# A change to a kernel

A Trainium2 kernel in raw Bass. Each change is traced through the code before it is run; then its result is given, and at the end why.

## The inputs

From the reference program:

~~~python
D_MODEL = 1024
BATCH = 1
SEQ = 128
DEPTH = 2
DEC_BATCH = 1
DEC_SEQ = 512
PAST_LEN = 128
GRID_W = 64
GLA_HEADS = 4
GLA_DK = 128
GLA_DV = 256
GLA_LOWRANK = 16
GLA_TAU = 16.0
GLA_CHUNK = 64
FNET_GROUPS = 4
FNET_DG = 128
PEER_HEADS = 8
PEER_NKEYS = 128
PEER_DQ = 256
PEER_TOPK = 16
PEER_EXPERTS = PEER_NKEYS * PEER_NKEYS
PEER_BLOCK = 128
ROPE_THETA = 10000.0
EPS = 1e-6
QK_W = GLA_HEADS * GLA_DK
V_W = GLA_HEADS * GLA_DV
F_W = FNET_GROUPS * FNET_DG
IN_W = 2 * QK_W + 2 * V_W + 2 * GLA_LOWRANK + F_W + 2 * D_MODEL
kernel_name = "hybrid_gla_fnet_peer_diffusion_step"
_drawn_inputs = setup_inputs
def setup_inputs(seed: int = 0) -> dict:
    key = jax.random.key(seed)
    ks = jax.random.split(key, 24)
    f32 = jnp.float32
    nrm = lambda k, shape, s: jax.random.normal(k, shape, f32) * s
    D = D_MODEL
    return {
        "x_prompt": nrm(ks[0], (BATCH, SEQ, D), 1.0),
        "x_sample": nrm(ks[1], (DEC_BATCH, DEC_SEQ, D), 1.0),
        "state_gla": nrm(ks[2], (DEC_BATCH, DEPTH, 2, GLA_HEADS, GLA_DK, GLA_DV), 2.0),
        "c": nrm(ks[3], (DEC_BATCH, D), 1.0),
        "c_ctx": nrm(ks[4], (D,), 1.0),
        "w_mod": nrm(ks[5], (DEPTH, D, 6 * D), 0.5 * D ** -0.5),
        "b_mod": nrm(ks[6], (DEPTH, 6 * D), 0.02),
        "norm1": 1.0 + nrm(ks[7], (DEPTH, D), 0.02),
        "w_in": nrm(ks[8], (DEPTH, D, IN_W), D ** -0.5),
        "w_af": nrm(ks[9], (DEPTH, GLA_LOWRANK, QK_W), GLA_LOWRANK ** -0.5),
        "b_af": nrm(ks[10], (DEPTH, QK_W), 0.1),
        "w_ab": nrm(ks[11], (DEPTH, GLA_LOWRANK, QK_W), GLA_LOWRANK ** -0.5),
        "b_ab": nrm(ks[12], (DEPTH, QK_W), 0.1),
        "gla_norm": 1.0 + nrm(ks[13], (DEPTH, V_W), 0.02),
        "w_gla_out": nrm(ks[14], (DEPTH, V_W, D), V_W ** -0.5),
        "w_four_out": nrm(ks[15], (DEPTH, F_W, D), F_W ** -0.5),
        "w_out": nrm(ks[16], (DEPTH, D, D), D ** -0.5),
        "norm2": 1.0 + nrm(ks[17], (DEPTH, D), 0.02),
        "w_query": nrm(ks[18], (DEPTH, D, PEER_HEADS * PEER_DQ), D ** -0.5),
        "sub_keys": nrm(ks[19], (DEPTH, PEER_HEADS, 2, PEER_NKEYS, PEER_DQ // 2), (PEER_DQ // 2) ** -0.5),
        "expert_u": nrm(ks[20], (DEPTH, PEER_EXPERTS, D), D ** -0.5),
        "expert_v": nrm(ks[21], (DEPTH, PEER_EXPERTS, D), 1.0),
        "final_norm": 1.0 + nrm(ks[22], (D,), 0.02),
    }
def setup_inputs(seed=0):
    import zlib
    import numpy as np
    out = dict(_drawn_inputs(seed))
    spreads = {}
    factors = {'state_gla': 2.973, 'gla_norm': 3.782, 'final_norm': 2.822}
    for name, (base, spread) in spreads.items():
        noise = np.random.default_rng([zlib.crc32(name.encode()), seed]).standard_normal(out[name].shape)
        drawn = base * np.exp(spread * noise) if base else spread * noise
        out[name] = __import__('jax').numpy.asarray(drawn.astype(out[name].dtype))
    for name, factor in factors.items():
        out[name] = (out[name] * factor).astype(out[name].dtype)
    return out
~~~

## The kernel

This version passes the check below. Parts that the changes do not touch are left out, as marked.

~~~python
from contextlib import ExitStack
import concourse.bass as bass
import numpy as np
from concourse import mybir
F32 = mybir.dt.float32
F32R = mybir.dt.float32r
U32 = mybir.dt.uint32
ALU = mybir.AluOpType
ACT = mybir.ActivationFunctionType
AX_X = mybir.AxisListType.X
P = 128
D = 1024
KC = D // P
DEPTH = 2
TP, TS = 128, 512
T = TP + TS
NT = T // P
GRID_W = 64
HEADS, DV = 4, 256
# ... lines 20 to 25 left out
PH = 8
NKEYS = 128
TOPK = 16
# ... lines 29 to 37 stand in the diff
Q0, K0, V0 = 0, QK_W, 2 * QK_W
R0 = V0 + V_W
L0 = R0 + V_W
U0 = L0 + 2 * LOWRANK
ZG0 = U0 + F_W
ZF0 = ZG0 + D
# ... lines 44 to 50 stand in the diff
OUT_SLOTS = [4, 5, 0, 1]
HEAD_FILLS = MOD_B
# ... lines 53 to 56 left out
def constants():
# ... lines 58 to 60 left out
    for base in (0, 64):
# ... lines 62 to 67 left out
    tok = np.arange(TS)
    row, col = tok // GRID_W, tok % GRID_W
    for base, pos in ((0, row), (64, col)):
# ... lines 71 to 85 left out
    lat = lat.reshape(4, P, 2, TS).transpose(1, 0, 2, 3).reshape(P, -1)
    ctx = np.stack([np.cos(a), -np.sin(a)], 1).reshape(P, -1) / np.sqrt(TP)
    return c, np.concatenate([lat, ctx], 1).astype(np.float32)
TT_W = 4 * 2 * TS + 2 * TP
# ... lines 90 to 96 stand in the diff
        off = cursor[0] if at is None else at[0]
        t = nc.alloc_sbuf_tensor_at(name, shape, dt, offset=off)
        nxt = (off + n + 31) & ~31
        if at is None:
            cursor[0] = nxt
        else:
            at[0] = nxt
        return t
    cst_at = cursor[0]
    cst = place("cst", [P, C_W])
    xT = place("xT", [P, KC, T])
    hL = place("hL", [P, KC, T], F32R, at=[cursor[0]])
    hT = place("hT", [P, KC, T])
# ... lines 110 to 115 stand in the diff
    rows = place("rows", [80, P])
    cols = place("cols", [P, 80])
    modT = place("modT", [P, 48, 2])
    nscale = place("nscale", [P, 2, KC, 2])
    rs_at = cursor[0]
    rs = place("rs", [P, T])
    base = cursor[0]
# ... lines 123 to 171 left out
        n, at = (KC if i < 3 else GROUPS), ring0 + (i + 1) * KC * WCOLS * 4
# ... lines 173 to 179 left out
        at = ring0 + (number + 1) % SLOTS * KC * WCOLS * 4
# ... lines 181 to 183 left out
    sg.append(place("sg0", [P, T], at=[ring0 + 4 * KC * WCOLS * 4 + 2 * GROUPS * P * 4]))
# ... lines 185 to 206 stand in the diff
    top = place("top", [P, NT, 2, TOPK], at=pq)
    ti = place("ti", [P, NT, 2, TOPK], U32, at=pq)
    tif = place("tif", [P, 2, NT, TOPK], at=pq)
    cand = place("cand", [P, NT, NCAND], at=pq)
# ... lines 211 to 213 left out
    parts = place("parts", [P, 4, NT, TOPK], at=pq)
    place_no = place("place_no", [P, NT, TOPK], at=pq)
    step = place("step", [P, 2, NT, TOPK], at=pq)
    rank_ab = place("rank_ab", [P, 2, NT, TOPK], at=pq)
# ... lines 218 to 243 stand in the diff
    rotT = cst[:, C_ROT:C_ROT + 128]
    iota = cst[:, C_IOTA:C_IOTA + 128]
    cos, sin = cst[:, C_COS:C_COS + TS], cst[:, C_SIN:C_SIN + TS]
    mask = [cst[:, C_MF:C_MF + 128].bitcast(U32), cst[:, C_MB:C_MB + 128].bitcast(U32)]
# ... lines 248 to 254 stand in the diff
            return semaphores[-1]
        def pool_load(name):
            return ctx.enter_context(nc.semaphore(name))
        s_const, s_x, s_rows = sem("const_loaded"), sem("x_loaded"), pool_load("rows_loaded")
# ... lines 259 to 269 stand in the diff
        s_econd, s_cond, s_mod, s_modT = sem("cond_exp"), sem("cond_ready"), sem("mod_mm"), sem("mod_ready")
# ... lines 271 to 277 left out
        s_am, s_a, s_ds, s_st = sem("att_mm"), sem("att_masked"), sem("dstate_mm"), sem("state_step")
# ... lines 279 to 285 left out
        s_wh = [sem(f"weights{i}_high") for i in range(4)]
        s_wl = [sem(f"weights{i}_low") for i in range(4)]
        s_ms, s_owh, s_owl = sem("merged_split"), sem("w_out_high"), sem("w_out_low")
        s_hms, s_os, s_fs = sem("mixer_h_split"), sem("o_split"), sem("fourier_split")
        s_qm, s_qc, s_kt, s_ktc, s_sm, s_sc = (sem("query_mm"), sem("query_copied"), sem("keys_turned"),
# ... lines 291 to 306 stand in the diff
            eng.wait_ge(semaphore, value)
            eng.sem_inc(s_passed, 1)
        for n, semaphore in enumerate(semaphores):
# ... lines 310 to 343 stand in the diff
                    hold(sp, s_qk, it + START)
                    sp.dma_start(slot[0][:, :, 0:P], w_in[l][:, bass.ds(h * P + Q0, P)].rearrange("(c p) n -> p c n", p=P)).then_inc(s_slot[0], 16)
                    sp.dma_start(slot[0][:, :, P:2 * P], w_in[l][:, bass.ds(h * P + K0, P)].rearrange("(c p) n -> p c n", p=P)).then_inc(s_slot[0], 16)
# ... lines 347 to 351 left out
                    sp.dma_start(slot[3][:, :, 0:P], w_in[l][:, bass.ds(h * P + U0, P)].rearrange("(c p) n -> p c n", p=P)).then_inc(s_slot[3], 16)
# ... lines 353 to 357 left out
                with sp.Fori(0, ZC) as z:
                    n = l * ZC + z
                    for i in range(4):
                        hold(sp, s_part[i], n + START)
                        w, c0 = ((w_in, ZG0), (w_in, ZF0), (w_gla_out, 0), (w_four_out, 0))[i]
                        sp.dma_start(wraw[i][:, :, :], w[l][:, bass.ds(z * P + c0, P)].rearrange("(c p) n -> p c n", p=P)).then_inc(s_slot[i], 16)
# ... lines 364 to 371 left out
                hold(sp, s_out, l * OC + (OC - 1) + START)
# ... lines 373 to 404 stand in the diff
            hold(sp, s_y, 32 + START)
        @block.gpsimd
        def _(pool):
# ... lines 408 to 410 left out
            with pool.Fori(0, DEPTH) as l:
# ... lines 412 to 421 left out
                with pool.Fori(0, HEADS) as h:
                    it = l * HEADS + h
                    hold(pool, s_gate, it + START)
                    pool.dma_start(wab[0:LOWRANK, 0, :], w_af[l][:, bass.ds(h * P, P)]).then_inc(s_wab, 16)
                    pool.dma_start(wab[LOWRANK:2 * LOWRANK, 1, :], w_ab[l][:, bass.ds(h * P, P)]).then_inc(s_wab, 16)
# ... lines 427 to 433 left out
                def resolve(h, sides):
# ... lines 435 to 444 left out
                    nc.gpsimd.tensor_tensor(wsel[:, 1:1 + sides, :, bass.ds(h * TOPK, TOPK)], hot[:, 0:sides, :, :, 0],
                                            hot[:, 0:sides, :, :, 1],
                                            ALU.add).then_inc(s_key, 1)
                load_keys(0)
                with pool.Fori(0, PH - 1) as h:
# ... lines 450 to 462 stand in the diff
                return pe.matmul(out, lhsT, rhs, start=first, stop=last)
            def both(big, small, lhsT, rhs, first, last):
                mm(big, lhsT, rhs[:, TP:T], first, last)
# ... lines 466 to 468 left out
            def three(bank, high, low, mov_high, mov_low, first, last_one):
                for q in range(2):
                    mm(ps[bank + q][:, 0:HALF], high, mov_high[:, halves[q]], first, False)
                for q in range(2):
                    mm(ps[bank + q][:, 0:HALF], high, mov_low[:, halves[q]], False, False)
                for q in range(2):
                    ins = mm(ps[bank + q][:, 0:HALF], low, mov_high[:, halves[q]], False, last_one)
                return ins
# ... lines 477 to 483 left out
            pe.transpose(ps[7][:, 0:24], rows0[:, :], ident[0:24, 0:24]).then_inc(s_rowsT, 1)
# ... lines 485 to 496 left out
            with pe.Fori(0, DEPTH) as l:
# ... lines 498 to 504 stand in the diff
                    def turn_row(s):
# ... lines 506 to 513 left out
                    for s in range(SLOTS):
                        pe.wait_ge(s_slot[s], 16 * fills_before(s, l) + 16 * b + 16 + START)
                        pe.wait_ge(s_mr, r0 + s - 1 + START)
                        for k in range(KC):
                            last = mm(ps[4 + s % 2][0:2, 0:WCOLS], scond[:, k, :], slot[s][:, k, :], k == 0, k == KC - 1)
                        last.then_inc(s_mod, 1)
# ... lines 520 to 526 stand in the diff
                    mm(ps[6][0:32, :], wlr[:, k, :], hT[:, k, TP:T], k == 0, k == KC - 1)
                    last = mm(ps[7][0:32, 0:TP], wlr[:, k, :], hT[:, k, 0:TP], k == 0, k == KC - 1)
# ... lines 529 to 536 left out
                def rope_partners(it):
# ... lines 538 to 540 left out
                    mm(ps[2][:, :], rotT, qk[:, 1, TP:T], True, True).then_inc(s_rot, 1)
                def head(h, more):
# ... lines 543 to 568 left out
                    for d in range(2):
                        for t in range(NT):
                            dst = ps[1][:, d * P:(d + 1) * P] if t == 0 else ps[2 * d][:, (t - 1) * P:t * P]
# ... lines 572 to 574 left out
                    for d in range(2):
                        for t in range(NT):
                            dst = ps[5][:, d * P:(d + 1) * P] if t == 0 else ps[4 + 2 * d][:, (t - 1) * P:t * P]
# ... lines 578 to 591 left out
                    for t in range(NT):
                        bank, at = 4 + t // 2, (t % 2) * DV
# ... lines 594 to 607 left out
                    for j in range(2):
                        for t in range(NT):
                            dst = ps[5][:, j * P:(j + 1) * P] if t == 0 else ps[4 + 2 * j][:, (t - 1) * P:t * P]
# ... lines 611 to 698 left out
                queries(0, l * PH, first=True)
                with pe.Fori(0, PH - 1) as h:
                    scores(l * PH + h)
# ... lines 702 to 780 stand in the diff
                for j in range(2):
# ... lines 782 to 789 left out
        def _(act):
            def af(out, in_, fn, **kw):
                return nc.scalar.activation(out, in_, fn, **kw)
            def rstd(before):
# ... lines 794 to 797 left out
                af(rs[:, :], rs[:, :], ACT.Exp, scale=-0.5).then_inc(s_rs, 1)
            def squares(before, chunk_ready=None, after_chunk=None):
                for k in range(KC):
                    if chunk_ready is not None:
                        act.wait_ge(chunk_ready[0], chunk_ready[1] + k + 1 + START)
                    af(hT[:, k, :], xT[:, k, :], ACT.Square).then_inc(s_sq, 1)
# ... lines 804 to 809 left out
            af(scond[:, :, 1], cols0[:, 0:8], ACT.Exp, scale=-1.0).then_inc(s_econd, 1)
            act.wait_ge(s_xc, NT * 2 + START)
            squares(0)
            with act.Fori(0, DEPTH) as l:
                with act.Fori(0, MOD_B) as b:
                    for s in range(SLOTS):
                        act.wait_ge(s_mod, l * (MOD_B * SLOTS) + b * SLOTS + s + 1 + START)
                        act.wait_ge(s_mt, l * MOD_B + b + START)
                        af(mrow[s][:, :], ps[4 + s % 2][0:2, 0:WCOLS], ACT.Copy).then_inc(s_mr, 1)
# ... lines 819 to 916 left out
                def high_out(chunk):
                    if chunk < OC:
                        i = chunk % 4
                        act.wait_ge(s_slot[OUT_SLOTS[i]], 16 * (fills_before(OUT_SLOTS[i], l) + OUT_FILLS[i] + chunk // 4 + 1) + START)
                        af(owH[i][:, :, :], oraw[i][:, :, :], ACT.Copy).then_inc(s_owh, 1)
# ... lines 922 to 924 left out
                def query_copies(it):
# ... lines 926 to 932 left out
                    af(skT[:, :, :], ps[7][:, 0:2 * P], ACT.Copy).then_inc(s_ktc, 1)
                def select_head(it, more):
# ... lines 935 to 938 left out
                    af(sc[:, 4, :, :], ps[6][:, 0:2 * P], ACT.Copy).then_inc(s_sc, 1)
# ... lines 940 to 943 left out
                query_copies(l * PH)
# ... lines 945 to 989 stand in the diff
        def _(dve):
            v = nc.vector
            tt, ts, stt = v.tensor_tensor, v.tensor_scalar, v.scalar_tensor_tensor
# ... lines 993 to 1004 left out
            def norm(before, scale_of, shift_of):
                dve.wait_ge(s_rs, before + 1 + START)
                for first in (0, KC // 2):
                    part = range(first, first + KC // 2)
                    normalise(part)
                    dve.drain()
# ... lines 1011 to 1016 stand in the diff
                t, j = i // 2, i % 2
                v.tensor_copy(xT[:, 4 * j:4 * j + 4, t * P:(t + 1) * P], ps[j][:, :].rearrange("p (a n) -> p a n", a=4)).then_inc(s_xc, 1)
# ... lines 1019 to 1026 left out
            tt(scond[:, :, 1], scond[:, :, 1], cols0[:, 0:8], ALU.mult).then_inc(s_cond, 1)
            with dve.Fori(0, DEPTH) as l:
# ... lines 1029 to 1037 left out
                with dve.Fori(0, MOD_B) as b:
                    dve.wait_ge(s_mt, l * MOD_B + b + 1 + START)
                    tt(modT[:, bass.ds(b * (2 * SLOTS), 2 * SLOTS), :], ps[6][:, 0:4 * SLOTS].rearrange("p (n q) -> p n q", q=2),
# ... lines 1041 to 1047 stand in the diff
                dve.drain()
                modulate(range(KC), lambda k, q: nscale[:, 0, k, q:q + 1], lambda k, q: modT[:, k, q:q + 1])
# ... lines 1050 to 1053 left out
                def head(h, more):
# ... lines 1055 to 1083 left out
                    tt(bx[:, 1, :], tmp[:, 1, :], gx[:, 1, :], ALU.add).then_inc(s_ex, 1)
# ... lines 1085 to 1117 left out
                    for j in range(2):
                        gn = cols[:, bass.ds(h * 2 + (64 + j), 1)]
                        dst = oT[:, bass.ds(h * 2 + j, 1), :].rearrange("p a n -> p (a n)")
# ... lines 1121 to 1142 left out
                def merge(z, more):
# ... lines 1144 to 1158 left out
                    for a in range(2):
                        for q in range(2):
                            half = slice(q * (T // 2), (q + 1) * (T // 2))
# ... lines 1162 to 1179 left out
                for chunk in range(OC):
                    dve.wait_ge(s_out, l * OC + chunk + 1 + START)
                    bank = 2 * (chunk % 4)
                    for a, lo, hi in ((0, 0, TP), (1, TP, T // 2), (1, T // 2, T)):
                        part = ps[bank][:, lo:hi] if hi <= T // 2 else ps[bank + 1][:, 0:T // 2]
# ... lines 1185 to 1189 left out
                def choose(h, more):
# ... lines 1191 to 1230 left out
                    tt(best[:, :, :], best[:, :, :], bsum[:, :].unsqueeze(2).to_broadcast([P, NT, TOPK]), ALU.subtract).then_inc(s_d, 1)
                    v.tensor_copy(parts[:, :, :, :], parts_int[:, :, :, :])
                    dve.wait_ge(s_key, it + START)
# ... lines 1234 to 1260 left out
                    tt(wsel[:, 0, :, bass.ds(h * TOPK, TOPK)], best[:, :, :],
                       bsum[:, :].unsqueeze(2).to_broadcast([P, NT, TOPK]), ALU.mult).then_inc(s_sel, 1)
# ... lines 1263 to 1354 stand in the diff
        return i if d == 0 else 1 - i
# ... lines 1356 to 1381 left out
~~~

## The check

Each version is built for the chip and then run in the instruction-level simulator with its race detector on. The run must end, and the outputs must be finite and agree with the reference within bounds. A version can fail by a data race, a semaphore race, a deadlock, NaN or inf, wrong values, a read of memory that it has not written, or a refusal by the build. The simulator fills memory that was never written with NaN and refuses most reads of bytes that still belong to an earlier tile. The race detector takes semaphore waits and drains, with what follows from them, as order. Queue order serves between TensorE's matmuls and transposes, except in the row-tile case below; on another engine it does not order a compute instruction's write after an earlier compute instruction's read, whatever the distance. It also counts as data races, when nothing orders them, two engines on one PSUM bank and 32-partition quadrant, reads included; two matmuls from different row tiles of one tiling mode into one bank and quadrant; and two Pool instructions in which different Q7 cores both read or both write the same 16 partitions, the cores being counted from each operand's start partition. A wait on an engine's compute instruction covers its earlier compute instructions. Most reads of SBUF or PSUM bytes last written under another tensor's name are refused, padding included.

## Change 1, to the kernel above

~~~diff
--- before.py
+++ after.py
@@ -29,9 +29,11 @@
 WIDE, NARROW = 4, 4
 NWIDE = WIDE * TOPK
 NCAND = NWIDE + (TOPK - WIDE) * NARROW
-EG = 4
-NG = NKEYS // EG
-NB = 8
+EXPERTS = NKEYS * NKEYS
+PICKS = PH * TOPK
+GS = 8
+NG = PICKS // GS
+U_RING, V_RING = 16, 16
 EPS = 1e-6
 ROPE_THETA = 10000.0
 LOWEST = -3.0e38
@@ -44,7 +46,7 @@
 C_ID, C_IOTA, C_ROT, C_COS, C_SIN = 0, 128, 256, 384, 896
 C_MF, C_MB, C_RESET, C_CDSD = 1408, 1536, 1664, 2304
 C_W = 2560
-START = 4
+START = 32
 SLOTS = 6
 WCOLS = 256
 MOD_B = 6 * D // (SLOTS * WCOLS)
@@ -90,7 +92,8 @@
 def build(nc, x_prompt, x_sample, state_gla, c, c_ctx, w_mod, b_mod, norm1, w_in, w_af, b_af, w_ab, b_ab,
           gla_norm, w_gla_out, w_four_out, w_out, norm2, w_query, sub_keys, expert_u, expert_v, final_norm,
           consts, fourier, y_prompt, y_sample, new_state):
-    wd = nc.dram_tensor("expert_weights", [DEPTH, NT, NKEYS, NKEYS, P], F32, kind="Internal").ap()
+    u_rows = expert_u.rearrange("l e d -> (l e) d")
+    v_rows = expert_v.rearrange("l e d -> (l e) d")
     cursor = [nc.sbuf_base + 31 & ~31]
     def place(name, shape, dt=F32, at=None):
         n = int(np.prod(shape[1:])) * 4
@@ -110,6 +113,7 @@
     ones = place("ones", [P, P])
     eps = place("eps", [P, 1])
     one = place("one", [P, 1])
+    lbase = place("lbase", [P, 1])
     rows0 = place("rows0", [24, P])
     cols0 = place("cols0", [P, 24])
     scond = place("scond", [P, KC, 2])
@@ -185,22 +189,10 @@
     sg.append(place("sg1", [P, T], at=[uT_at]))
     assert uT_at + T * 4 <= ring0
     p = [base]
-    wselT = place("wselT", [P, 3, T], at=p)
+    wsel = place("wsel", [P, 3, NT, P], at=p)
+    idx = place("idx", [P, NT, P], U32, at=p)
     pq = [p[0]]
-    wsel = place("wsel", [P, 3, NT, P], at=pq)
-    hotA = place("hotA", [P, 2, NB, P], at=p)
-    hotB = place("hotB", [P, 2, NB, P], at=p)
     qryT = place("qryT", [P, 2, T], at=pq)
-    dg = [cst_at + C_ROT * 4]
-    hot16 = place("hot16", [P, 2, 2, 2 * NB, NKEYS // 8], at=dg)
-    hot8 = place("hot8", [P, 2, 2, 2 * NB, 8], at=dg)
-    low_int = place("low_int", [P, 2, P], U32, at=dg)
-    low_digit = place("low_digit", [P, 2, P], at=dg)
-    assert dg[0] <= cst_at + C_W * 4
-    dg = [rs_at]
-    key_int = place("key_int", [P, 2, P], U32, at=dg)
-    high_int = place("high_int", [P, 2, P], U32, at=dg)
-    high_digit = place("high_digit", [P, 2, P], at=[rs_at])
     skey = place("skey", [P, 2, P], at=pq)
     skT = place("skT", [P, 2, P], at=pq)
     sc = place("sc", [P, NT, 2, P], at=pq)
@@ -218,26 +210,15 @@
     hot = place("hot", [P, 2, NT, TOPK, TOPK], at=pq)
     bsum = place("bsum", [P, NT], at=pq)
     assert pq[0] <= ring0
-    wb = [p[0]]
-    wbuf = [place(f"wbuf{i}", [P, NKEYS, P], at=wb) for i in range(2)]
-    assert wb[0] <= nc.sbuf_usable_end, (wb[0], nc.sbuf_usable_end)
-    e = [base]
-    uH = [place(f"uH{i}", [P, KC, P], F32R, at=e) for i in range(2)]
-    uL = [place(f"uL{i}", [P, KC, P], F32R, at=e) for i in range(2)]
-    gel = [place(f"gel{i}", [P, T], at=e) for i in range(2)]
-    assert e[0] <= p[0]
-    vraw = [place(f"vraw{i}", [P, D], at=e) for i in range(2)]
-    vH = [place(f"vH{i}", [P, D], F32R, at=e) for i in range(EG)]
-    vL = [place(f"vL{i}", [P, D], F32R, at=e) for i in range(EG)]
-    wex = [place(f"wex{i}", [P, T], at=e) for i in range(2)]
-    cH = [place(f"cH{i}", [P, T], F32R, at=e) for i in range(EG)]
-    cL = [place(f"cL{i}", [P, T], F32R, at=e) for i in range(EG)]
-    assert e[0] <= p[0] + NKEYS * P * 4
-    e = [p[0] + NKEYS * P * 4]
-    usb = [place(f"usb{i}", [P, D], at=e) for i in range(EG)]
-    accT = place("accT", [P, KC, T], at=e)
-    hH = place("hH", [P, KC, T], F32R, at=e)
-    assert e[0] <= nc.sbuf_usable_end
+    e = [p[0]]
+    ubuf = [place(f"ubuf{i}", [P, D], at=e) for i in range(U_RING)]
+    vbuf = [place(f"vbuf{i}", [P, D], at=e) for i in range(V_RING)]
+    diag = [place(f"diag{i}", [P, GS, P], at=e) for i in range(2)]
+    araw = [place(f"araw{i}", [P, GS], at=e) for i in range(2)]
+    gel = [place(f"gel{i}", [P, GS], at=e) for i in range(2)]
+    coef = [place(f"coef{i}", [P, GS], at=e) for i in range(2)]
+    onat = place("onat", [P, D], at=e)
+    assert e[0] <= nc.sbuf_usable_end, (e[0], nc.sbuf_usable_end)
     xnat = place("xnat", [P, NT, D], at=[base])
     ynat = place("ynat", [P, NT, D], at=[base])
     ident = cst[:, C_ID:C_ID + 128]
@@ -248,7 +229,8 @@
     reset = cst[:, C_RESET:C_RESET + T]
     cdsd = cst[:, C_CDSD:C_CDSD + 256]
     with ExitStack() as ctx:
-        ps = [ctx.enter_context(nc.psum_tensor(f"bank{i}", [P, 512], F32)) for i in range(8)]
+        pair = [ctx.enter_context(nc.psum_tensor(f"pair{i}", [P, D], F32)) for i in range(4)]
+        ps = [pair[i // 2][:, (i % 2) * 512:(i % 2 + 1) * 512] for i in range(8)]
         semaphores = []
         def sem(name):
             semaphores.append(ctx.enter_context(nc.semaphore(name)))
@@ -259,11 +241,9 @@
         s_slot = [sem(f"slot{i}_loaded") for i in range(SLOTS)]
         s_wlr, s_wab, s_init, s_table = pool_load("wlr_loaded"), pool_load("wab_loaded"), pool_load("states_loaded"), sem("table_loaded")
         s_skey = pool_load("subkeys_loaded")
-        s_u = [sem(f"expert_u{i}_loaded") for i in range(EG)]
-        s_v = [sem(f"expert_v{i}_loaded") for i in range(2)]
-        s_w = [sem(f"expert_w{i}_loaded") for i in range(2)]
+        s_gu = [pool_load(f"u_rows{i}_gathered") for i in range(U_RING)]
+        s_gv = [pool_load(f"v_rows{i}_gathered") for i in range(V_RING)]
         s_new, s_y = sem("new_state_stored"), sem("y_stored")
-        s_wst = [sem(f"weights{i}_stored") for i in range(2)]
         s_set = sem("constants_set")
         s_xt, s_xc = sem("x_turned"), sem("x_copied")
         s_rowsT, s_cols = sem("rows_turned"), sem("cols_ready")
@@ -291,16 +271,14 @@
                                               sem("keys_copied"), sem("score_mm"), sem("scores_copied"))
         s_eq, s_key = sem("rank_onehots"), sem("keys_resolved")
         s_d, s_e, s_sel = sem("best_minus_max"), sem("best_exp"), sem("slots_chosen")
-        s_tm, s_tc = sem("slots_turned"), sem("slots_ready")
         s_tab = sem("tables_loaded")
-        s_digit = sem("digit_onehots")
-        s_hotA, s_hotB, s_wm, s_wc = sem("key1_onehots"), sem("key2_onehots"), sem("weights_mm"), sem("weights_copied")
-        s_utm, s_utc, s_um2, s_gel, s_coef, s_vm2, s_acc, s_x2 = (
-            sem("u_turned"), sem("uT_copied"), sem("expert_a"), sem("gelu_done"), sem("coef_ready"), sem("expert_out"),
-            sem("expert_added"), sem("x_done"))
+        s_idx = sem("experts_chosen")
+        s_xn, s_dot, s_gel, s_coef, s_diag = (sem("x_natural"), sem("dots_done"), sem("gelu_done"), sem("coef_ready"),
+                                            sem("diagonals_ready"))
+        s_pv, s_on2, s_ot, s_xu, s_x2 = (sem("v_rows_added"), sem("expert_out_copied"), sem("expert_out_turned"),
+                                         sem("tile_updated"), sem("x_done"))
         s_yt, s_yc = sem("y_turned"), sem("y_copied")
         s_zero = sem("zeros_set")
-        s_hs, s_ul, s_vh, s_vl = sem("h_split"), sem("uT_split"), sem("v_high"), sem("v_split")
         s_mr, s_mt, s_scf = sem("mod_row_copied"), sem("mod_turned"), sem("scores_used")
         s_passed = sem("waits_passed")
         def hold(eng, semaphore, value):
@@ -310,34 +288,25 @@
             (nc.sync, nc.scalar, nc.vector, nc.tensor)[n % 4].sem_inc(semaphore, START)
         nc.all_engine_barrier()
         block = ctx.enter_context(nc.Block())
-        NWG = T // 4
         ZC, OC = KC, KC
         def wcols_at(w, l, c0):
             return w[l][:, bass.ds(c0, WCOLS)].rearrange("(c p) n -> p c n", p=P)
-        def digit_product(engine, hot, b, a, q):
-            tok = slice(q * NB, (q + 1) * NB)
-            return engine.tensor_tensor(
-                hot[:, q, :, :].rearrange("p n (u v) -> p n u v", v=8),
-                hot16[:, b, a, tok, :].unsqueeze(3).to_broadcast([P, NB, NKEYS // 8, 8]),
-                hot8[:, b, a, tok, :].unsqueeze(2).to_broadcast([P, NB, NKEYS // 8, 8]), ALU.mult)
+        def gathered(ring, layer, n):
+            return 16 * (layer * (NT * PICKS // ring) + n // ring + 1)
         @block.sync
         def _(sp):
             sp.dma_start(cst[:, 0:C_ROT], consts[:, 0:C_ROT]).then_inc(s_const, 16)
+            sp.dma_start(cst[:, C_ROT:C_W], consts[:, C_ROT:C_W]).then_inc(s_tab, 16)
             sp.dma_start(xnat[:, 0, :], x_prompt[0]).then_inc(s_x, 16)
             sp.dma_start(xnat[:, 1:NT, :], x_sample[0].rearrange("(t p) d -> p t d", p=P)).then_inc(s_x, 16)
             with sp.Fori(0, DEPTH) as l:
                 hold(sp, s_x2, l * KC + START)
-                hold(sp, s_vm2, l * (NG * KC) + START)
                 hold(sp, s_out, l * OC + START)
                 hold(sp, s_qm, l * PH + START)
-                for i in range(2):
-                    hold(sp, s_wst[i], l * (WST[i] * 16) + START)
                 with sp.Fori(0, MOD_B) as b:
                     for s in range(SLOTS):
                         hold(sp, s_mod, l * (MOD_B * SLOTS) + b * SLOTS + START)
                         sp.dma_start(slot[s][:, :, :], wcols_at(w_mod, l, b * (SLOTS * WCOLS) + s * WCOLS)).then_inc(s_slot[s], 16)
-                hold(sp, s_wm, l * NWG + START)
-                sp.dma_start(cst[:, C_ROT:C_W], consts[:, C_ROT:C_W]).then_inc(s_tab, 16)
                 hold(sp, s_mod, l * (MOD_B * SLOTS) + MOD_B * SLOTS + START)
                 with sp.Fori(0, HEADS) as h:
                     it = l * HEADS + h
@@ -373,32 +342,6 @@
                 with sp.Fori(0, PH) as h:
                     hold(sp, s_qm, l * PH + h + START)
                     sp.dma_start(slot[0][:, :, :], wcols_at(w_query, l, h * WCOLS)).then_inc(s_slot[0], 16)
-                def load_u(n, g):
-                    hold(sp, s_utm, l * NKEYS + n * EG + (g - EG + 1) + START)
-                    sp.dma_start(usb[g][:, :], expert_u[l][bass.ds((n * EG + g) * P, P), :]).then_inc(s_u[g], 16)
-                for t in range(NT):
-                    if t == NT - 1:
-                        hold(sp, s_wst[1], (l + 1) * (WST[1] * 16) + START)
-                        for g in range(EG):
-                            load_u(0, g)
-                    hold(sp, s_wc, l * NWG + (t + 1) * (P // 4) + START)
-                    sp.dma_start(wd[l][t], wbuf[t % 2][:, :, :]).then_inc(s_wst[t % 2], 16)
-                def load_group(n, more):
-                    i0 = l * NKEYS + n * EG
-                    for g in range(EG):
-                        b = g % 2
-                        hold(sp, s_coef, i0 + g - 1 + START)
-                        sp.dma_start(wex[b][:, :].rearrange("p (t n) -> p t n", n=P),
-                                     wd[l][:, :, bass.ds(n * EG + g, 1), :].rearrange("t j a n -> j t (a n)")).then_inc(s_w[b], 16)
-                        hold(sp, s_vl, i0 + g - 1 + START)
-                        sp.dma_start(vraw[b][:, :], expert_v[l][bass.ds((n * EG + g) * P, P), :]).then_inc(s_v[b], 16)
-                        if more:
-                            load_u(n + 1, g)
-                for i in range(2):
-                    hold(sp, s_wst[i], (l + 1) * (WST[i] * 16) + START)
-                with sp.Fori(0, NG - 1) as n:
-                    load_group(n, True)
-                load_group(NG - 1, False)
             hold(sp, s_yc, NT * 2 + START)
             sp.dma_start(y_prompt[0], ynat[:, 0, :]).then_inc(s_y, 16)
             sp.dma_start(y_sample[0].rearrange("(t p) d -> p t d", p=P), ynat[:, 1:NT, :]).then_inc(s_y, 16)
@@ -450,13 +393,26 @@
                     load_keys(h + 1)
                     resolve(h, 2)
                 resolve(PH - 1, 1)
-                with pool.Fori(0, T // (2 * NB * 2)) as g2:
-                    for b in range(2):
-                        g = l * (T // (2 * NB)) + g2 * 2 + b
-                        hold(pool, s_digit, g + 1 + START)
-                        for q in range(2):
-                            hold(pool, s_wm, g * 4 + (q * 2 - 2) + START)
-                            digit_product(nc.gpsimd, hotB, b, 1, q).then_inc(s_hotB, 1)
+                hold(pool, s_idx, l + 1 + START)
+                def gather_u(n, j):
+                    at = n * GS + j
+                    if j == 0 and n >= U_RING // GS:
+                        hold(pool, s_dot, l * (NT * NG) + n - U_RING // GS + 1 + START)
+                    pool.indirect_dma_start(ubuf[at % U_RING][:, :], None, u_rows, bass.IndirectOffsetOnAxis(
+                        ap=idx[:, at // PICKS, at % PICKS:at % PICKS + 1], axis=0)).then_inc(s_gu[at % U_RING], 16)
+                def gather_v(n, j):
+                    at = n * GS + j
+                    if at >= V_RING:
+                        hold(pool, s_pv, l * (NT * PICKS) + at - V_RING + 1 + START)
+                    pool.indirect_dma_start(vbuf[at % V_RING][:, :], None, v_rows, bass.IndirectOffsetOnAxis(
+                        ap=idx[:, at // PICKS, at % PICKS:at % PICKS + 1], axis=0)).then_inc(s_gv[at % V_RING], 16)
+                for j in range(GS):
+                    gather_u(0, j)
+                for n in range(NT * NG):
+                    for j in range(GS):
+                        if n + 1 < NT * NG:
+                            gather_u(n + 1, j)
+                        gather_v(n, j)
         @block.tensor
         def _(pe):
             def mm(out, lhsT, rhs, first, last):
@@ -498,7 +454,7 @@
                 pe.wait_ge(s_rows, l * 96 + 48 + 96)
                 pe.wait_ge(s_cols, l + 1 + START)
                 pe.transpose(ps[7][:, 0:80], rows[:, :], ident[0:80, 0:80]).then_inc(s_rowsT, 1)
-                pe.wait_ge(s_acc, l * (NG * KC) + START)
+                pe.wait_ge(s_x2, l * KC + START)
                 hold(pe, s_cols, l + 2 + START)
                 with pe.Fori(0, MOD_B) as b:
                     r0 = l * (MOD_B * SLOTS) + b * SLOTS
@@ -520,7 +476,7 @@
                         if s >= 1:
                             turn_row(s - 1)
                     turn_row(SLOTS - 1)
-                pe.wait_ge(s_tab, 16 * l + 16 + START)
+                pe.wait_ge(s_tab, 16 + START)
                 pe.wait_ge(s_wlr, 16 * l + 16)
                 for k in range(KC):
                     pe.wait_ge(s_h, l * (2 * KC) + k + 1 + START)
@@ -702,79 +658,36 @@
                     queries(h + 1, l * PH + h + 1)
                 scores(l * PH + PH - 1)
                 pe.wait_ge(s_sc, l * PH + PH + START)
-                pe.wait_ge(s_sel, l * PH + PH + START)
-                pe.wait_ge(s_key, l * PH + PH + START)
-                for a in range(3):
-                    for t in range(NT):
-                        dst = ps[3][:, a * P:(a + 1) * P] if t == NT - 1 else ps[a][:, t * P:(t + 1) * P]
-                        last = pe.transpose(dst, wsel[:, a, t, :], ident)
-                last.then_inc(s_tm, 1)
-                hold(pe, s_tc, l + 1 + START)
-                with pe.Fori(0, NWG // 4) as g:
-                    for b in range(4):
-                        n = l * NWG + g * 4 + b
-                        if b % 2 == 0:
-                            pe.wait_ge(s_hotA, l * (T // NB) + g * 2 + b // 2 + 1 + START)
-                            pe.wait_ge(s_hotB, l * (T // NB) + g * 2 + b // 2 + 1 + START)
-                        pe.wait_ge(s_wc, n - 3 + START)
-                        for q in range(4):
-                            at = b // 2, (b % 2) * 4 + q
-                            last = mm(ps[4 + b][:, q * P:(q + 1) * P], hotB[:, at[0], at[1], :], hotA[:, at[0], at[1], :], True, True)
-                        last.then_inc(s_wm, 1)
-                def turn(n, g):
-                    i = l * NKEYS + n * EG + g
-                    pe.wait_ge(s_u[g], 16 * (l * NG + n + 1) + START)
-                    pe.wait_ge(s_ul, i + START)
+                def turn_x(t):
+                    if t >= 2:
+                        pe.wait_ge(s_dot, l * (NT * NG) + (t - 1) * NG + START)
                     for k in range(KC):
-                        last = pe.transpose(ps[k // 4][:, (k % 4) * P:(k % 4 + 1) * P], usb[g][:, k * P:(k + 1) * P], ident)
-                    last.then_inc(s_utm, 1)
-                def group(n, more):
-                    i0 = l * NKEYS + n * EG
-                    k0 = (l * NG + n) * KC
-                    for g in range(EG):
-                        if g + 1 < EG:
-                            turn(n, g + 1)
-                        pe.wait_ge(s_ul, i0 + g + 1 + START)
-                        if g == 1:
-                            pe.wait_ge(s_acc, k0 - 1 + START)
-                        if g >= 1:
-                            pe.wait_ge(s_gel, i0 + g - 1 + START)
-                        for k in range(KC):
-                            if g == 0 and k % (KC // 2) == 0:
-                                pe.wait_ge(s_hs, l * 2 + k // (KC // 2) + 1 + START)
-                            last = three(2 + 2 * (g % 2), uH[g % 2][:, k, :], uL[g % 2][:, k, :], hH[:, k, :], hL[:, k, :],
-                                         k == 0, k == KC - 1)
-                        last.then_inc(s_um2, 1)
-                    def out_part(k, g):
-                        kk = slice(k * P, (k + 1) * P)
-                        return three(OUT_BANKS[k], vH[g][:, kk], vL[g][:, kk], cH[g][:, :], cL[g][:, :],
-                                     g == 0, g == EG - 1)
-                    for k in range(2):
-                        if k == 0:
-                            pe.wait_ge(s_acc, k0 + START)
-                        else:
-                            pe.wait_ge(s_gel, i0 + EG - 1 + START)
-                        for g in range(EG - 1):
-                            if k == 0:
-                                pe.wait_ge(s_vl, i0 + g + 1 + START)
-                                pe.wait_ge(s_coef, i0 + g + 1 + START)
-                            out_part(k, g)
-                    if more:
-                        turn(n + 1, 0)
-                    pe.wait_ge(s_vl, i0 + EG + START)
-                    pe.wait_ge(s_coef, i0 + EG + START)
-                    for k in range(2):
-                        out_part(k, EG - 1).then_inc(s_vm2, 1)
-                    for k in range(2, KC):
-                        if k > 2:
-                            pe.wait_ge(s_acc, k0 + (1 if k == 3 else k - 1) + START)
-                        for g in range(EG):
-                            last = out_part(k, g)
-                        last.then_inc(s_vm2, 1)
-                turn(0, 0)
-                with pe.Fori(0, NG - 1) as n:
-                    group(n, True)
-                group(NG - 1, False)
+                        last = pe.transpose(pair[t % 2][:, k * P:(k + 1) * P], hT[:, k, t * P:(t + 1) * P], ident)
+                    last.then_inc(s_xn, 1)
+                def turn_out(t):
+                    pe.wait_ge(s_on2, l * NT + t + 1 + START)
+                    for k in range(KC):
+                        last = pe.transpose(pair[2 + t % 2][:, k * P:(k + 1) * P], onat[:, k * P:(k + 1) * P], ident)
+                    last.then_inc(s_ot, 1)
+                turn_x(0)
+                turn_x(1)
+                for n in range(NT * NG):
+                    t, g = n // NG, n % NG
+                    if g == 0 and t >= 2:
+                        pe.wait_ge(s_xu, l * (NT - 1) + t - 1 + START)
+                    pe.wait_ge(s_diag, l * (NT * NG) + n + 1 + START)
+                    for j in range(GS):
+                        at = n * GS + j
+                        pe.wait_ge(s_gv[at % V_RING], gathered(V_RING, l, at))
+                        for q in range(2):
+                            last = mm(pair[2 + t % 2][:, q * 512:(q + 1) * 512], diag[n % 2][:, j, :],
+                                      vbuf[at % V_RING][:, q * 512:(q + 1) * 512], at % PICKS == 0, at % PICKS == PICKS - 1)
+                        last.then_inc(s_pv, 1)
+                    if g == 3 and t >= 1:
+                        turn_out(t - 1)
+                    if g == 9 and 1 <= t < NT - 1:
+                        turn_x(t + 1)
+                turn_out(NT - 1)
                 sum_squares(2 * l + 2)
             pe.wait_ge(s_h, (2 * DEPTH + 1) * KC + START)
             for t in range(NT):
@@ -945,45 +858,24 @@
                 with act.Fori(0, PH - 1) as h:
                     select_head(l * PH + h, True)
                 select_head(l * PH + PH - 1, False)
-                act.wait_ge(s_tm, l + 1 + START)
-                for a in range(3):
-                    af(wselT[:, a, 0:TS], ps[a][:, :], ACT.Copy)
-                    last = af(wselT[:, a, TS:T], ps[3][:, a * P:(a + 1) * P], ACT.Copy)
-                last.then_inc(s_tc, 1)
-                for t in range(NT):
-                    if t >= 2:
-                        hold(act, s_wst[t % 2], l * (WST[t % 2] * 16) + (t // 2) * 16 + START)
-                    with act.Fori(0, P // 16) as g:
-                        for b in range(4):
-                            act.wait_ge(s_wm, l * NWG + t * (P // 4) + g * 4 + b + 1 + START)
-                            af(wbuf[t % 2][:, :, bass.ds(g * 16 + b * 4, 4)].rearrange("p i n -> p n i"),
-                               ps[4 + b][:, :].rearrange("p (n i) -> p n i", n=4), ACT.Copy).then_inc(s_wc, 1)
-                hold(act, s_wst[1], (l + 1) * (WST[1] * 16) + START)
-                def high_u(i, b):
-                    act.wait_ge(s_utm, i + 1 + START)
-                    act.wait_ge(s_um2, i - 1 + START)
-                    af(uH[b][:, 0:4, :], ps[0][:, :], ACT.Copy)
-                    af(uH[b][:, 4:8, :], ps[1][:, :], ACT.Copy).then_inc(s_utc, 1)
-                def group(n, more):
-                    i0 = l * NKEYS + n * EG
-                    for g in range(EG):
-                        if g + 1 < EG:
-                            high_u(i0 + g + 1, (g + 1) % 2)
-                        act.wait_ge(s_um2, i0 + g + 1 + START)
-                        act.wait_ge(s_coef, i0 + g - 1 + START)
-                        b = 2 + 2 * (g % 2)
-                        af(gel[g % 2][:, 0:T // 2], ps[b][:, 0:T // 2], ACT.Gelu_apprx_tanh)
-                        af(gel[g % 2][:, T // 2:T], ps[b + 1][:, 0:T // 2], ACT.Gelu_apprx_tanh).then_inc(s_gel, 1)
-                        act.wait_ge(s_v[g % 2], 16 * (l * (NKEYS // 2) + n * (EG // 2) + g // 2 + 1) + START)
-                        if g == 0:
-                            act.wait_ge(s_vm2, (l * NG + n) * KC + START)
-                        af(vH[g][:, :], vraw[g % 2][:, :], ACT.Copy).then_inc(s_vh, 1)
-                    if more:
-                        high_u(i0 + EG, 0)
-                high_u(l * NKEYS, 0)
-                with act.Fori(0, NG - 1) as n:
-                    group(n, True)
-                group(NG - 1, False)
+                def copy_out(t):
+                    act.wait_ge(s_pv, l * (NT * PICKS) + (t + 1) * PICKS + START)
+                    if t >= 1:
+                        act.wait_ge(s_ot, l * NT + t + START)
+                    af(onat[:, :], pair[2 + t % 2][:, :], ACT.Copy).then_inc(s_on2, 1)
+                for n in range(NT * NG):
+                    t, g = n // NG, n % NG
+                    act.wait_ge(s_dot, l * (NT * NG) + n + 1 + START)
+                    af(gel[n % 2][:, :], araw[n % 2][:, :], ACT.Gelu_apprx_tanh).then_inc(s_gel, 1)
+                    act.wait_ge(s_coef, l * (NT * NG) + n + 1 + START)
+                    if n >= 2:
+                        act.wait_ge(s_pv, l * (NT * PICKS) + (n - 1) * GS + START)
+                    for j in range(GS):
+                        last = af(diag[n % 2][:, j, :], ident, ACT.Copy, scale=coef[n % 2][:, j:j + 1])
+                    last.then_inc(s_diag, 1)
+                    if g == 2 and t >= 1:
+                        copy_out(t - 1)
+                copy_out(NT - 1)
                 squares(2 * l + 2, (s_x2, l * KC))
             act.wait_ge(s_new, DEPTH * HEADS * 2 * 16 + START)
         @block.vector
@@ -1011,6 +903,7 @@
                     modulate(part, scale_of, shift_of)
             v.memset(ones[:, :], 1.0)
             v.memset(eps[:, :], EPS)
+            v.memset(lbase[:, :], 0.0)
             v.memset(one[:, :], 1.0).then_inc(s_set, 1)
             for i in range(2 * NT):
                 dve.wait_ge(s_xt, i + 1 + START)
@@ -1041,7 +934,7 @@
                        cols[:, bass.ds(b * (2 * SLOTS), 2 * SLOTS)].unsqueeze(2).to_broadcast([P, 2 * SLOTS, 2]),
                        ALU.add).then_inc(s_modT, 1)
                 dve.drain()
-                dve.wait_ge(s_tab, 16 * l + 16 + START)
+                dve.wait_ge(s_tab, 16 + START)
                 for a in range(2):
                     stt(nscale[:, a, :, :], modT[:, 8 + 24 * a:16 + 24 * a, :], 1.0,
                         cols[:, 48 + 8 * a:56 + 8 * a].unsqueeze(2).to_broadcast([P, KC, 2]), ALU.add, ALU.mult)
@@ -1263,92 +1156,51 @@
                 with dve.Fori(0, PH - 1) as h:
                     choose(h, True)
                 choose(PH - 1, False)
-                hold(dve, s_tc, l + 1 + START)
-                for t in range(NT):
-                    tile = slice(t * P, (t + 1) * P)
-                    dve.drain()
-                    v.tensor_copy(key_int[:, :, :], wselT[:, 1:3, tile])
-                    dve.drain()
-                    ts(high_int[:, :, :], key_int[:, :, :], 3, None, ALU.logical_shift_right)
-                    ts(low_int[:, :, :], key_int[:, :, :], 7, None, ALU.bitwise_and)
-                    dve.drain()
-                    v.tensor_copy(high_digit[:, :, :], high_int[:, :, :])
-                    v.tensor_copy(low_digit[:, :, :], low_int[:, :, :])
-                    dve.drain()
-                    with dve.Fori(0, P // (4 * NB)) as g2:
-                        for b in range(2):
-                            g = l * (T // (2 * NB)) + (t * P // (2 * NB) + b) + g2 * 2
-                            tok = g2 * (4 * NB) + b * (2 * NB)
-                            dve.wait_ge(s_hotB, g * 2 - 2 + START)
-                            for dst, digit, w in ((hot16, high_digit, NKEYS // 8), (hot8, low_digit, 8)):
-                                last = tt(dst[:, b, :, :, :], digit[:, :, bass.ds(tok, 2 * NB)].unsqueeze(3).to_broadcast([P, 2, 2 * NB, w]),
-                                          iota[:, 0:w].unsqueeze(1).unsqueeze(1).to_broadcast([P, 2, 2 * NB, w]), ALU.is_equal)
-                            last.then_inc(s_digit, 1)
-                            dve.drain()
-                            tt(hot8[:, b, 0, :, :], hot8[:, b, 0, :, :],
-                               wselT[:, 0, bass.ds(tok + t * P, 2 * NB)].unsqueeze(2).to_broadcast([P, 2 * NB, 8]), ALU.mult)
-                            dve.drain()
-                            for q in range(2):
-                                dve.wait_ge(s_wm, g * 4 + (q * 2 - 2) + START)
-                                digit_product(v, hotA, b, 0, q).then_inc(s_hotA, 1)
-                hold(dve, s_wst[1], (l + 1) * (WST[1] * 16) + START)
-                def split_h(part):
-                    v.tensor_copy(hH[:, part, :], hT[:, part, :])
-                    dve.drain()
-                    tt(hL[:, part, :], hT[:, part, :], hH[:, part, :].bitcast(F32), ALU.subtract).then_inc(s_hs, 1)
-                split_h(slice(0, KC // 2))
-                def low_u(i, b):
-                    dve.wait_ge(s_utc, i + 1 + START)
-                    for q in range(2):
-                        last = tt(uL[b][:, 4 * q:4 * q + 4, :], ps[q][:, :].rearrange("p (k n) -> p k n", k=4),
-                                  uH[b][:, 4 * q:4 * q + 4, :].bitcast(F32), ALU.subtract)
-                    last.then_inc(s_ul, 1)
-                def group(n, more):
-                    i0 = l * NKEYS + n * EG
-                    k0 = (l * NG + n) * KC
-                    for g in range(EG):
-                        if g + 1 < EG:
-                            low_u(i0 + g + 1, (g + 1) % 2)
-                        b = g % 2
-                        dve.wait_ge(s_w[b], 16 * (l * (NKEYS // 2) + n * (EG // 2) + g // 2 + 1) + START)
-                        dve.wait_ge(s_gel, i0 + g + 1 + START)
-                        if g == 0:
-                            dve.wait_ge(s_vm2, k0 + START)
-                        tt(gel[b][:, :], gel[b][:, :], wex[b][:, :], ALU.mult)
-                        dve.drain()
-                        v.tensor_copy(cH[g][:, :], gel[b][:, :])
-                        dve.drain()
-                        tt(cL[g][:, :], gel[b][:, :], cH[g][:, :].bitcast(F32), ALU.subtract).then_inc(s_coef, 1)
-                        dve.wait_ge(s_vh, i0 + g + 1 + START)
-                        tt(vL[g][:, :], vraw[b][:, :], vH[g][:, :].bitcast(F32), ALU.subtract).then_inc(s_vl, 1)
-                    if more:
-                        low_u(i0 + EG, 0)
+                dve.drain()
+                dve.wait_ge(s_key, l * PH + PH + START)
+                stt(wsel[:, 1, :, :], wsel[:, 1, :, :], float(NKEYS), wsel[:, 2, :, :], ALU.mult, ALU.add)
+                dve.drain()
+                ts(idx[:, :, :], wsel[:, 1, :, :], lbase[:, :], None, ALU.add).then_inc(s_idx, 1)
+                dve.drain()
+                ts(lbase[:, :], lbase[:, :], float(EXPERTS), None, ALU.add)
+                def coefficients(n):
+                    t, g = n // NG, n % NG
+                    dve.wait_ge(s_gel, l * (NT * NG) + n + 1 + START)
+                    tt(coef[n % 2][:, :], gel[n % 2][:, :], wsel[:, 0, t, g * GS:(g + 1) * GS], ALU.mult).then_inc(s_coef, 1)
+                def update(t):
+                    dve.wait_ge(s_ot, l * NT + t + 1 + START)
+                    at = slice(t * P, (t + 1) * P)
+                    q = 0 if t == 0 else 1
                     for k in range(KC):
-                        dve.wait_ge(s_vm2, k0 + k + 1 + START)
-                        bank = OUT_BANKS[k]
-                        for q in range(2):
-                            half = slice(q * (T // 2), (q + 1) * (T // 2))
-                            last = tt(accT[:, k, half], accT[:, k, half], ps[bank + q][:, 0:T // 2], ALU.add)
-                        last.then_inc(s_acc, 1)
-                low_u(l * NKEYS, 0)
-                split_h(slice(KC // 2, KC))
-                v.memset(accT[:, :, :], 0.0)
-                with dve.Fori(0, NG - 1) as n:
-                    group(n, True)
-                group(NG - 1, False)
-                dve.drain()
-                for k in range(KC):
-                    stt(xT[:, k, 0:TP], accT[:, k, 0:TP], modT[:, 40 + k, 0:1], xT[:, k, 0:TP], ALU.mult, ALU.add)
-                    stt(xT[:, k, TP:T], accT[:, k, TP:T], modT[:, 40 + k, 1:2], xT[:, k, TP:T], ALU.mult, ALU.add).then_inc(s_x2, 1)
+                        last = stt(xT[:, k, at], pair[2 + t % 2][:, k * P:(k + 1) * P], modT[:, 40 + k, q:q + 1], xT[:, k, at],
+                                   ALU.mult, ALU.add)
+                        if t == NT - 1:
+                            last.then_inc(s_x2, 1)
+                    if t < NT - 1:
+                        last.then_inc(s_xu, 1)
+                for n in range(NT * NG):
+                    t, g = n // NG, n % NG
+                    if g == 0:
+                        dve.wait_ge(s_xn, l * NT + t + 1 + START)
+                    for j in range(GS):
+                        at = n * GS + j
+                        dve.wait_ge(s_gu[at % U_RING], gathered(U_RING, l, at))
+                        last = v.tensor_tensor_reduce(ubuf[at % U_RING][:, :], pair[t % 2][:, :], ubuf[at % U_RING][:, :],
+                                                      1.0, 0.0, ALU.mult, ALU.add, araw[n % 2][:, j:j + 1])
+                        if j == 1 and n >= 1:
+                            coefficients(n - 1)
+                    last.then_inc(s_dot, 1)
+                    if g == 8 and t >= 1:
+                        update(t - 1)
+                coefficients(NT * NG - 1)
+                update(NT - 1)
             norm(2 * DEPTH, lambda k, q: cols0[:, 16 + k:17 + k], lambda k, q: None)
             for i in range(2 * NT):
                 dve.wait_ge(s_yt, i + 1 + START)
                 t, j = i // 2, i % 2
                 v.tensor_copy(ynat[:, t, j * 512:(j + 1) * 512], ps[4 + j][:, :]).then_inc(s_yc, 1)
-WST = [3, 2]
 def fills_before(s, l):
     return l * FILLS[s]
-OUT_BANKS = [6, 2, 4, 6, 4, 6, 4, 6]
 STEP_BANKS = [(3, 7), (1, 2)]
 def step_chunk(i, d):
     if i < 2:
~~~

### Trace

1. Inventory, in diff order.
 - Constants: `GS = 8`, so `NG = PICKS // GS` = 16; the U and V rings have 16 slots each; `START` goes from 4 to 32.
 - DRAM scratch `wd` goes; `u_rows` and `v_rows` are [32768, 1024] views.
 - SBUF: `lbase` is new. `wsel` and `idx` sit at `base`. `ubuf`, `vbuf`, `diag`, `araw`, `gel`, `coef` and `onat` start at `p[0]`. The digit, `wbuf` and split buffers go.
 - PSUM: four two-bank `pair` tensors; `ps[i]` are slices of them.
 - Semaphores: 32 gather ones, plus idx, xn, dot, diag, pv, on2, ot and xu.
 - sync: tables load once; the expert loads go.
 - Pool: digit products become indirect gathers.
 - PE: `turn_x`, diagonal matmuls, `turn_out`.
 - ACT: gelu, diagonals, `copy_out`.
 - DVE: indices, dots, coefficients, `update`.

2. Space. Below `base`: cst 10240, xT 20480, hT 20480 (hL shares its address), ones 512, eps/one/lbase 96, rows0 512, cols0 96, scond 64, rows 512, cols 320, modT 384, nscale 128, rs 2560. That makes 56384. Then wsel 7680, idx 2560, rings 2 × 65536, diag 8192, six 32-byte buffers 192, onat 4096: 153792. The old layout needed 7680 + 16384 + 131072 = 155136 above a base only 32 bytes lower. The new end is 1312 bytes below an end that already fit. The `pq` chain from `qryT` on starts 10240 above base rather than 15360, so it fits below `ring0`.

3. Tables. Does anything still overwrite `cst[:, C_ROT:C_W]`? Only `hot16`, `hot8`, `low_int` and `low_digit` did, and all are removed. One load gives `s_tab` = 16 + START, and PE and DVE now wait for exactly that in both layers.

4. Indices. Pool writes `wsel[:, 1:3]` for seven heads and one side of the last. DVE runs `dve.drain()`, waits `s_key` at l*8+8, forms key1*128+key2 in place, drains, then adds `lbase` into U32. The largest value is 32767, exact in fp32 and inside the 32768 rows. `lbase` is zeroed by memset, and its update follows a drain after the reading `ts`. Layer 0 reads 0 and layer 1 reads 16384. The removed PE wait on `s_sel` has no reader left to protect: `wsel[:, 0]` is now read by DVE, which wrote it, behind drains.

5. First gathers over old bytes. `ubuf` and `vbuf` cover qryT, skey, sc, hot and most of the weight slots. Are those readers finished? `s_idx` is a DVE increment after all `choose` calls and after the final `s_key`. The score copies feeding `choose` follow the PE score matmuls. `hold(pool, s_idx, l + 1 + START)` therefore closes the overlap. In layer 1 it also covers the previous layer's ring users, since DVE waited `s_ot` for every tile.

6. U ring. Group 0 fills slots 0-7, group 1 slots 8-15. Group 2 waits `s_dot` for 1 group, group 3 for 2, group 79 for 78, whose last member is group 77 on the same slots. DVE waits `gathered`: pick 0 gives 16, pick 16 gives 32, pick 639 gives 640; layer 1 begins at 656. Gather semaphores come from `pool_load`, outside the START list, and the waits omit START. Each slot has one DMA in flight, so no two DMAs can mix their increments.

7. V ring. Pick 16 waits `s_pv` 1, pick 639 waits 624, which is pick 623 done. PE increments once per pick after both halves. The wait closes reuse.

8. Small double buffers. At group 2, `araw[0]` is rewritten at j=0; `coefficients(0)` ran in group 1 after `s_gel` 1, so ACT has read it. `gel[0]` at n=2 follows ACT's wait for `s_coef` 2. `coef[0]` at n=2 follows `s_gel` 3, issued after the diagonals of n=0 and n=1. `diag[0]` at n=2 waits `s_pv` 8, all eight picks of group 0. In each case a cross-engine wait orders the reuse.

9. X banks. `turn_x(0)` and `turn_x(1)` write banks 0-3 after the final `s_sc`; ACT's score copies are then complete. `turn_x(2)` at t=1, g=9 waits `s_dot` 16, so tile 0's reads of `pair[0]` are over; `turn_x(4)` waits 48. DVE reads the other pair meanwhile. `hT` is still the normalised input: the next `squares` waits `s_x2`, which needs the last `s_ot`, a PE increment after every `turn_x`.

10. Output banks. Tile t accumulates in `pair[2 + t % 2]`, one bank per half, starting at pick 0 and stopping at pick 127. `copy_out(t)` waits (t+1)*128 picks. `turn_out(t)` waits `s_on2` before overwriting that pair, and `update(t)` waits `s_ot`. Tile 2 waits `s_xu` 1 (tile 0 updated), tile 4 waits 3 (tile 2 updated). In layer 1 the base is l*4, matching four increments per layer. `onat` is reused only after `s_ot` for t tiles.

11. Does the cycle through four engines stall? DVE at (t,8) needs `turn_out(t-1)`, placed after PE group (t,3). That needs coefficients of (t,3), given in DVE group (t,4), and `copy_out` after ACT (t,2). DVE at (t,0) needs `turn_x(t)` from PE (t-1,9), with coefficients given at (t-1,10). Pool's U wait for group n+1 needs dots through n-1; its V wait in group n needs matmuls through n-2. None points forward. The tail `coefficients(79)`, last diagonals, `copy_out(4)`, `turn_out(4)`, `update(4)` is a straight chain.

12. Layer end. `update(4)` releases chunk 0 by `s_x2` while DVE still reads banks 4 and 5 for chunks 1-7. `sum_squares` may start then; its banks are in lines left out, so no collision is shown. The next layer's mod matmuls on banks 4 and 5 wait the full `s_x2`. The row transpose in bank 7 is safe: `pair[3]` was last read in `update(3)`, before any `s_x2`.

13. Operands. `tensor_tensor_reduce` has one PSUM input and one SBUF input, legal by the Trainium skill's PSUM page, and reads two banks; its output overwrites `ubuf` element for element. The diagonal copy passes a [P, 1] scale to ScalarE. Matmul halves are 512 fp32 columns, one bank each. The Trainium skill does not give the builder's argument list for the reduce. No Pool instruction names PSUM.

14. Values. u·h, gelu, times the slot weight, then diag(coef).T @ v gives each token's sum. Transposing back puts feature k*128+p on partition p, matching `xT` and `modT[:, 40 + k]`. Tile 0 uses column 0, the rest column 1, as the old TP split did.

15. Weighing. No printed line fails. The riskiest new access is the turning of `onat` back into the accumulating pair and its reuse two tiles on, closed by `pe.wait_ge(s_xu, l * (NT - 1) + t - 1 + START)`. What remains open is the unseen `sum_squares` bank and the builder's acceptance of the reduce. The forecast is a pass.

Verdict before the run: it passes the check (chance of passing: 75 in 100).

### Result

The version passed the check. It also gave the right result on a Trainium2 chip.

## Why change 1 passed

A near version read memory that it had not written, or went out of bounds:

~~~text
RuntimeError: Attempt to read data for sbuf tensor araw0_188 (id: 145) accessed memory that's potentially conflicting with
  - owL0_122 (line 101, 
~~~

From that version to this one:

~~~diff
--- before.py
+++ after.py
@@ -274,5 +274,5 @@
         s_tab = sem("tables_loaded")
         s_idx = sem("experts_chosen")
-        s_xn, s_a, s_gel, s_coef, s_diag = (sem("x_natural"), sem("dots_done"), sem("gelu_done"), sem("coef_ready"),
+        s_xn, s_dot, s_gel, s_coef, s_diag = (sem("x_natural"), sem("dots_done"), sem("gelu_done"), sem("coef_ready"),
                                             sem("diagonals_ready"))
         s_pv, s_on2, s_ot, s_xu, s_x2 = (sem("v_rows_added"), sem("expert_out_copied"), sem("expert_out_turned"),
@@ -398,5 +398,5 @@
                     at = n * GS + j
                     if j == 0 and n >= U_RING // GS:
-                        hold(pool, s_a, l * (NT * NG) + n - U_RING // GS + 1 + START)
+                        hold(pool, s_dot, l * (NT * NG) + n - U_RING // GS + 1 + START)
                     pool.indirect_dma_start(ubuf[at % U_RING][:, :], None, u_rows, bass.IndirectOffsetOnAxis(
                         ap=idx[:, at // PICKS, at % PICKS:at % PICKS + 1], axis=0)).then_inc(s_gu[at % U_RING], 16)
@@ -661,5 +661,5 @@
                 def turn_x(t):
                     if t >= 2:
-                        pe.wait_ge(s_a, l * (NT * NG) + (t - 1) * NG + START)
+                        pe.wait_ge(s_dot, l * (NT * NG) + (t - 1) * NG + START)
                     for k in range(KC):
                         last = pe.transpose(pair[t % 2][:, k * P:(k + 1) * P], hT[:, k, t * P:(t + 1) * P], ident)
@@ -866,5 +866,5 @@
                 for n in range(NT * NG):
                     t, g = n // NG, n % NG
-                    act.wait_ge(s_a, l * (NT * NG) + n + 1 + START)
+                    act.wait_ge(s_dot, l * (NT * NG) + n + 1 + START)
                     af(gel[n % 2][:, :], araw[n % 2][:, :], ACT.Gelu_apprx_tanh).then_inc(s_gel, 1)
                     act.wait_ge(s_coef, l * (NT * NG) + n + 1 + START)
@@ -1158,6 +1158,4 @@
                 choose(PH - 1, False)
                 dve.drain()
-                for i in range(2):
-                    v.memset(araw[i][:, :], 0.0)
                 dve.wait_ge(s_key, l * PH + PH + START)
                 stt(wsel[:, 1, :, :], wsel[:, 1, :, :], float(NKEYS), wsel[:, 2, :, :], ALU.mult, ALU.add)
@@ -1192,5 +1190,5 @@
                         if j == 1 and n >= 1:
                             coefficients(n - 1)
-                    last.then_inc(s_a, 1)
+                    last.then_inc(s_dot, 1)
                     if g == 8 and t >= 1:
                         update(t - 1)
~~~

The easiest break was the ACT wait that orders the first Gelu behind the DVE dot products: `act.wait_ge(s_dot, l * (NT * NG) + n + 1 + START)`. It counts only dots because `s_dot` is a new Python name.

The near version called this semaphore `s_a`. That name was already bound by `s_am, s_a, s_ds, s_st = sem("att_mm"), sem("att_masked"), ...`, and the later assignment rebinds it. The attention code, whose uses of `s_a` are all left out, would then raise and wait on "dots_done" as well. At layer 0, n = 0 the ACT wait asks for 33, and the preset gives 32. One attention increment is therefore enough to open it before any dot.

The message reports a read of `araw0` over bytes of `owL0`. The reader is likely `af(gel[n % 2][:, :], araw[n % 2][:, :], ACT.Gelu_apprx_tanh)`, although the message does not name the instruction. The near version even had `v.memset(araw[i][:, :], 0.0)`, yet the read still met the older tile, so the read ran ahead of DVE. The passing version drops the memset and is clean, because the reduces write all eight columns before `s_dot` rises.

The deciding rule, that the later assignment replaces the name for every user, is Python's own; both assignments are printed.

The trace in hindsight. The forecast was right. Steps 6, 8, 9 and 11 decided it: they follow the waits on dots, coefficients, `s_pv` and tiles, and their counts recount correctly. Step 1 lists the new semaphores, but no step checks whether a new name rebinds one already in use. Step 8 opens at the reuse of `araw[0]` in group 2 and does not examine its first read, where the near version failed. Step 12 rests on the left-out banks of `sum_squares`, and steps 5 and 9 partly on left-out score code. The result settles that the builder accepts `tensor_tensor_reduce` with these operands. It also settles that the detector saw no collision at the layer end.

To carry over. When a change adds semaphores to a long function by tuple assignment, check each new Python name against every name bound earlier, because a rebound name merges two counts and opens the first wait early. Then trace the first read of each new buffer as well as its reuse.
